# A change to a kernel

A Trainium2 kernel in raw Bass. Each change is traced through the code before it is run; then its result is given, and at the end why.

## The inputs

From the reference program:

~~~python
D_MODEL = 1024
BATCH = 1
SEQ = 128
DEPTH = 4
DEC_BATCH = 1
DEC_SEQ = 512
PAST_LEN = 128
GRID_W = 64
N_MIXERS = 4
HEAD_DIM = 64
N_HEADS = D_MODEL // HEAD_DIM
N_KV = N_HEADS // 4
GQA_GROUP = N_HEADS // N_KV
DIFF_HEADS = D_MODEL // (2 * HEAD_DIM)
POOL_WINDOWS = (2, 4, 8, 16)
POOL_GROUPS = len(POOL_WINDOWS)
POOL_CH = D_MODEL // POOL_GROUPS
WINDOW = 128
Q_BLOCK = 128
D_FF = ((8 * D_MODEL // 3 + 127) // 128) * 128
CONV_W = 3
ROPE_THETA = 10000.0
EPS = 1e-6
NEG = -1e30
N_POOL = (DEPTH + 3) // 4
N_GQA = (DEPTH + 2) // 4
N_DIFF = (DEPTH + 1) // 4
N_WIN = DEPTH // 4
kernel_name = "hybrid_dit_prefix_ctx_step"
F32 = jnp.float32
~~~

The reference program's inputs, by name, type and shape:

~~~text
x_prompt: float32 [1, 128, 1024]
x_sample: float32 [1, 512, 1024]
cache_gqa_k: float32 [1, 1, 128, 4, 64]
cache_gqa_v: float32 [1, 1, 128, 4, 64]
cache_diff_k: float32 [1, 1, 128, 8, 2, 64]
cache_diff_v: float32 [1, 1, 128, 8, 128]
cache_win_k: float32 [1, 1, 128, 4, 64]
cache_win_v: float32 [1, 1, 128, 4, 64]
c: float32 [1, 1024]
c_ctx: float32 [1024]
norm1_g: float32 [4, 1024]
norm2_g: float32 [4, 1024]
w_mod: float32 [4, 1024, 6144]
b_mod: float32 [4, 6144]
ffn_w_in: float32 [4, 1024, 5632]
ffn_conv_w: float32 [4, 3, 5632]
ffn_conv_b: float32 [4, 5632]
ffn_w_out: float32 [4, 2816, 1024]
pool_w: float32 [1, 4, 256, 256]
pool_scale: float32 [1, 1024]
gqa_w_qkv: float32 [1, 1024, 1536]
gqa_q_norm: float32 [1, 64]
gqa_k_norm: float32 [1, 64]
gqa_w_o: float32 [1, 1024, 1024]
diff_w_qkv: float32 [1, 1024, 3072]
diff_q_norm: float32 [1, 64]
diff_k_norm: float32 [1, 64]
diff_lambda_q1: float32 [1, 64]
diff_lambda_k1: float32 [1, 64]
diff_lambda_q2: float32 [1, 64]
diff_lambda_k2: float32 [1, 64]
diff_sub_norm: float32 [1, 128]
diff_w_o: float32 [1, 1024, 1024]
win_w_qkv: float32 [1, 1024, 1536]
win_q_norm: float32 [1, 64]
win_k_norm: float32 [1, 64]
win_sink: float32 [1, 16]
win_w_o: float32 [1, 1024, 1024]
~~~

## The kernel

This version passes the check below. Parts that the changes do not touch are left out, as marked.

~~~python
import math
from contextlib import ExitStack
import numpy as np
import concourse.bass as bass
from concourse import mybir
F32 = mybir.dt.float32
F32R = mybir.dt.float32r
ALU = mybir.AluOpType
ACT = mybir.ActivationFunctionType
AX_X = mybir.AxisListType.X
ds = bass.ds
P = 128
# ... lines 13 to 16 left out
DEPTH = 4
# ... lines 18 to 29 left out
KT = D_MODEL // P
NT = (SEQ + DEC_SEQ) // P
CTX0, LAT0 = 1, SEQ + 2
COLS = SEQ + DEC_SEQ + 4
TOK = SEQ + DEC_SEQ
HALF = TOK // 2
BANK = 512
UNITS = 8
UNIT = 512
FF_TILES = D_FF // P
ITERS = FF_TILES // 2
MOD_PASSES = 12
# ... lines 42 to 46 left out
MIX_CHUNKS = [1, 5, 8, 5]
QKV_CHUNKS = [0, 3, 6, 3]
FIRST_CHUNK = [sum(MIX_CHUNKS[:l]) + ITERS * l for l in range(DEPTH)]
FFN_CHUNK = [FIRST_CHUNK[l] + MIX_CHUNKS[l] for l in range(DEPTH)]
N_CHUNKS = FFN_CHUNK[-1] + ITERS
PLAIN = [sum(MIX_CHUNKS[:l]) + l for l in range(DEPTH)]
PRODUCTS = 7
# ... lines 54 to 58 left out
V_BMOD, V_N1, V_N2, V_CONV = 0, 48, 56, 64
V_LAYER = V_CONV + ITERS * 4 * 4
# ... lines 61 to 63 left out
V_ALL = V_SUM + 2
R_QN, R_KN, R_SUB, R_LAM, R_SINK = 0, 3 * DH, 6 * DH, 8 * DH, 12 * DH
R_ALL = R_SINK + HEADS
MOD_SH1, MOD_SC1, MOD_G1, MOD_SH2, MOD_SC2, MOD_G2 = (8 * i for i in range(6))
B_XT = 16512
B_H = B_XT + 4 * KT * COLS
B_W = B_H + 2 * 4 * KT * TOK
# ... lines 71 to 77 left out
class Steps:
    def __init__(self, eng, sem):
        self.eng, self.sem, self.n, self.loop = eng, sem, 0, 0
# ... lines 81 to 88 stand in the diff
    with ExitStack() as ctx:
        place = [B_C]
        def at(name, shape, dtype, offset):
            return nc.alloc_sbuf_tensor_at(name, shape, dtype, offset=offset)
# ... lines 93 to 97 left out
        def sem(name):
            return ctx.enter_context(nc.semaphore(name))
        def sems(name, n):
            return [sem(f"{name}{i}") for i in range(n)]
# ... lines 102 to 106 left out
        W = 4 * UNITS * UNIT
        w_stage = at("w_stage", [P, UNITS, UNIT], F32, B_W)
        w_hi = at("w_hi", [P, UNITS, UNIT], F32R, B_W + W)
        w_lo = at("w_lo", [P, UNITS, UNIT], F32R, B_W + 2 * W)
# ... lines 111 to 116 left out
        C = 4 * COLS + -4 * COLS % 32
        m_gap = at("m_gap", [P, 2, KT, 2 * P], F32, B_N)
        m_half = at("m_half", [P, KT, 2 * P], F32, B_N)
        B_U = B_N + M // 2
        u_raw = [at(f"u_raw{i}", [P, COLS], F32, B_U + i * C) for i in range(2)]
        conv = [at(f"conv{i}", [P, COLS], F32, B_U + (2 + i) * C) for i in range(2)]
# ... lines 123 to 129 stand in the diff
        h_f32 = at("h_f32", [P, KT, TOK], F32, B_T)
        t_lo = at("t_lo", [P, KT, TOK], F32R, B_T)
        t_hi = at("t_hi", [P, 2, 4, HALF], F32R, B_T + 4 * KT * TOK)
# ... lines 133 to 139 stand in the diff
        xs = [at(f"xs{i}", [P, COLS], F32, B_T + 4 * KT * TOK + i * C) for i in range(2)]
        assert B_NORM + 3 * C <= B_T + 4 * KT * TOK
        qkv = {3: at("qkv", [P, NT, 3 * UNIT], F32, B_N), 6: at("qkv_d", [P, NT, 6 * UNIT], F32, B_N)}
# ... lines 143 to 177 left out
        KQ_CACHE, KQ_KC, KQ_QC, KQ_Q = 4, 5, 6, 7
# ... lines 179 to 188 left out
        vec = const("vec_sb", [P, V_ALL])
# ... lines 190 to 197 left out
        part_z = const("part_z", [P, HALF])
# ... lines 199 to 220 left out
        psA = ctx.enter_context(nc.psum_tensor("psA", [P, 4, BANK], F32))
        psB = ctx.enter_context(nc.psum_tensor("psB", [P, 4, BANK], F32))
        s_small = sem("small_loaded")
        s_x = sems("x_loaded", 2)
        s_w = sems("w_loaded", 2)
# ... lines 226 to 231 left out
        s_kv_out = sem("kv_stored")
# ... lines 233 to 242 left out
        s_wlo = sem("w_lo_ready")
        s_wused = sem("w_used")
        s_wohi = sem("wo_hi_ready")
        s_wolo = sem("wo_lo_ready")
        s_mraw = sem("mod_rows_computed")
# ... lines 248 to 260 left out
        s_mh = sems("mod_half_loaded", 2)
        s_mg = sems("mod_gap_loaded", 2)
        s_pad = sem("u_edges_cleared")
        s_hf = sem("h_f32_ready")
# ... lines 265 to 271 stand in the diff
        s_ev = sem("products_copied")
        s_cv = sem("products_added")
        s_c22 = sem("last_half_added")
# ... lines 275 to 277 left out
        s_silu = sem("silu_done")
# ... lines 279 to 286 stand in the diff
        s_band = sem("band_ready")
# ... lines 288 to 335 left out
        SECOND = slice(LAT0 + HALF - SEQ, LAT0 + DEC_SEQ)
        A, B = slice(0, HALF), slice(HALF, TOK)
        LOW, HIGH = slice(0, 4), slice(4, KT)
        X_HI = (h_hi[:, LOW, A], h_hi[:, HIGH, A], t_hi[:, 1], t_hi[:, 0], h_hi[:, LOW, B], h_hi[:, HIGH, B], h_lo[:, LOW, B])
        X_LO = (h_lo[:, LOW, A], h_lo[:, HIGH, A], t_lo[:, HIGH, B], t_lo[:, LOW, A], t_lo[:, LOW, B], h_lo[:, HIGH, B],
                t_lo[:, HIGH, A])
        T_HI = (X_HI[3], X_HI[2], X_HI[4], X_HI[6])
        T_LO = (X_LO[3], X_LO[2], X_LO[4], X_LO[6])
# ... lines 344 to 353 stand in the diff
            return m + (1, 11, 21)[l]
        def gap_loads(l, m):
            return 2 * l + (m == MOD_PASSES - 1)
        def vcol(c, n=1):
            return vec[:, c:c + n] if isinstance(c, int) else vec[:, ds(c, n)]
# ... lines 359 to 363 left out
        NORMED = {0: []}
# ... lines 365 to 373 left out
        UNIT_AT = {(("c", h) if j == 0 else (h, j)): u for u, (h, j) in enumerate(UNITS_G)}
# ... lines 375 to 377 left out
        for g in range(KV_HEADS):
            first = UNIT_AT[GROUP * g, 1]
# ... lines 380 to 472 left out
        last = max(D_BC)
# ... lines 474 to 1336 left out
        def qkv_dve(dve, own, lo_w, l, entry_keys=None, entry_query=None):
# ... lines 1338 to 1673 left out
        def _(sp):
            def load_w(c, half, before):
                if before is not None:
                    sp.wait_ge(s_wlo, UNITS * before + UNITS // 2 * (half + 1))
                load_half(c, half)
            def load_half(c, half):
                n = UNITS // 2
                sp.dma_start(w_stage[:, half * n:(half + 1) * n, :],
                             t["weights"][ds(SOURCE.get(c, c) if isinstance(c, int) else c, 1), :, half * n * UNIT:(half + 1) * n * UNIT]
                             .rearrange("a p n -> (a p) n")).then_inc(s_w[half], 16)
            def load_wo(q):
                sp.dma_start(wo_stage[:, :, :],
                             t["w_out"][ds(q, 1), :, :].rearrange("a p n -> (a p) n")).then_inc(s_wo, 16)
# ... lines 1687 to 1695 left out
            def load_m_half(l, m, g):
                sp.dma_start(m_half[:, :, :],
                             t["w_mod"][ds(mod_pass(l, m), 1), :, g, :].rearrange("a p n -> (a p) n")
                             ).then_inc(s_mh[g], 16)
            def used_m_half(l, m, g):
                sp.wait_ge(s_mraw, mod_pass(l, m) * 2 + (g + 1))
# ... lines 1702 to 1720 left out
            for l in range(DEPTH):
                c0, o0 = FIRST_CHUNK[l], PLAIN[l]
# ... lines 1723 to 1735 stand in the diff
                        sp.dma_start(mask_raw[:, :, :].rearrange("p a n -> p (a n)"), t["mask"]).then_inc(s_mask, 16)
                    if l == 2:
                        for h in range(2):
                            sp.dma_start(k_cache_d[h][:, :], t["ck2"][:, h * P:(h + 1) * P]).then_inc(s_kc[h], 16)
                    else:
                        sp.dma_start(k_cache[:, :], t[f"ck{l}"]).then_inc(s_kvc, 16)
# ... lines 1742 to 1751 left out
                    for h in range(DIFF_HEADS if l == 2 else 0):
# ... lines 1753 to 1756 left out
                        sp.dma_start(v_cache_d[h % 2][:, :], t["cv2"][:, h * P:(h + 1) * P]).then_inc(s_vc[h % 2], 16)
                    sp.wait_ge(s_att[l], ATT_DONE[l])
                    if l == 2:
                        load_w(c0 + nq, 1, o0 + nq - 1)
                    sp.wait_ge(s_kv_out, 32 * l)
# ... lines 1762 to 1791 stand in the diff
                next_wo(0)
# ... lines 1793 to 1809 stand in the diff
        @block.gpsimd
        def _(pool):
# ... lines 1812 to 1824 left out
            for l in range(DEPTH):
# ... lines 1826 to 1848 left out
                for s in SLOTS_D if l == 2 else ():
                    if 0 <= s < len(UNITS_D):
# ... lines 1851 to 1856 left out
                        pool_own.wait()
                        pool.tensor_tensor(a, a, b, ALU.add).then_inc(s_p[l], 1)
                    for job in D_ST.get(s, ()):
                        n = ST_ORDER[job]
# ... lines 1861 to 1917 stand in the diff
                for n, (wp, xp) in enumerate(((w[0], x[0]), (w[0], x[1]), (w[1], x[0]))):
# ... lines 1919 to 1994 left out
            for l in range(DEPTH):
# ... lines 1996 to 2088 left out
                def product_u(it, p, q):
                    first = isinstance(it, int) and it == 1
                    if q == 0:
                        if first and p == 0:
                            pe.wait_ge(s_u, 4 * l + 2)
                        elif not first:
                            pe.wait_ge(s_ev, nth(l, it, p, 5, -5))
                    elif q == 1 or q == 3:
                        if not (first and p == 0):
                            pe.wait_ge(s_cv, nth(l, it, p, 2, -1 if q == 1 else 0))
                    else:
# ... lines 2100 to 2106 stand in the diff
                        for n, (w, x) in enumerate(((w_hi, X_HI), (w_hi, X_LO), (w_lo, X_HI))):
# ... lines 2108 to 2110 left out
                    ins.then_inc(s_su, 1)
                def out_pass(it, last=False):
# ... lines 2113 to 2125 left out
                    for d in range(KT):
# ... lines 2127 to 2133 left out
                        if d == 0 and more and not last:
                            pe.wait_ge(s_modok, mod_pass(l, it) + 1)
# ... lines 2136 to 2147 stand in the diff
                def ffn_iter(it):
                    for q in range(PRODUCTS):
# ... lines 2150 to 2152 left out
                    out_pass(it - 1)
# ... lines 2154 to 2160 stand in the diff
                    u_tile(ft)
                    if l == 0:
                        if ft == 2:
                            pe.wait_ge(s_modok, MOD_PASSES)
# ... lines 2165 to 2173 left out
                out_pass(ITERS - 1, True)
# ... lines 2175 to 2185 stand in the diff
                m = n - 1
                if n == 1:
                    act.wait_ge(s_mxxadd, d // 4 + 1)
                if second:
                    act.wait_ge(s_mxadd[l], d + 1)
# ... lines 2191 to 2197 stand in the diff
                act.activation(dst[:, :], xT[:, d, :], ACT.Square).then_inc(s_sq, 1)
# ... lines 2199 to 2222 left out
            for l in range(DEPTH):
                if l:
                    norm_act(2 * l)
                c0, o0 = FIRST_CHUNK[l], PLAIN[l]
                if l == 0:
                    pool_act(act, own, split_w, square)
                else:
# ... lines 2230 to 2236 stand in the diff
                        act.wait_ge(s_lam, 1)
# ... lines 2238 to 2242 left out
                    for c in range(nq):
                        for j in range(NT):
# ... lines 2245 to 2251 stand in the diff
                                entry_query()
                            if j < NT - 1:
                                act.wait_ge(s_qp[l], c * (NT - 1) + j + 1)
                            else:
                                act.wait_ge(s_wused, UNITS * (o0 + c + 1))
# ... lines 2257 to 2276 left out
                cf, oF = FFN_CHUNK[l], PLAIN[l] + MIX_CHUNKS[l]
# ... lines 2278 to 2288 left out
                def first_part(it, p):
                    if not (isinstance(it, int) and (it, p) == (1, 0)):
                        act.wait_ge(s_cv, nth(l, it, p, 2, -1))
                    taken(it, p, 0, part_y[:, :], psA[:, 3 * p, 0:HALF]).then_inc(s_ev, 1)
                def second_part(it, p):
                    act.wait_ge(s_conv, it * 4 + (4 * ITERS * l + 2 * p - 1))
                    taken(it, p, 2, u_raw[0][:, SECOND], psA[:, 3 * p, 0:HALF]).then_inc(s_ev, 1)
                def third_part(it, p):
                    if not (isinstance(it, int) and (it, p) == (1, 0)):
                        act.wait_ge(s_c22, nth(l, it, p, 1, 0))
                    taken(it, p, 3, part_z[:, :], psA[:, 2, 0:HALF]).then_inc(s_ev, 1)
                def fourth_part(it, p):
                    act.wait_ge(s_conv, it * 4 + (4 * ITERS * l + 2 * p))
                    taken(it, p, 4, u_raw[1][:, SECOND], psA[:, 3 * p, 0:HALF]).then_inc(s_ev, 1)
# ... lines 2303 to 2306 left out
                def conv_begin(it, ft, dst):
# ... lines 2308 to 2313 left out
                    else:
                        act.wait_ge(s_ev, nth(l, it, ft // 2, 5, 5))
                        act.wait_ge(s_c22, nth(l, it, ft // 2, 1, 1))
                    v = it * 16 + (l * V_LAYER + V_CONV + 4 * ft)
                    act.activation(dst[:, 1:COLS - 1], u_raw[ft % 2][:, 1:COLS - 1], ACT.Identity, bias=vcol(v + 3),
                                   scale=vcol(v + 1)).then_inc(s_cb, 1)
                def conv_first(it, ft):
# ... lines 2321 to 2342 stand in the diff
                def ghi(it, p, src=conv[0], dst=g_hi):
                    act.wait_ge(s_gate, it * 2 + (2 * ITERS * l + p + 1))
# ... lines 2345 to 2351 stand in the diff
                def wohi(it, f):
# ... lines 2353 to 2407 stand in the diff
                conv_first(0, 0)
# ... lines 2409 to 2433 stand in the diff
                fourth_part(it, 1)
# ... lines 2435 to 2441 left out
                if more:
                    for u in range(4):
# ... lines 2444 to 2450 stand in the diff
                        for u in range(4, UNITS):
                            split_next(u)
        @block.vector
        def _(dve):
# ... lines 2455 to 2459 left out
            def mod_bias(l, m, parts, count):
                dve.wait_ge(s_mod, count)
                sums = mod_sums[:, :, :]
                if len(parts.shape) == 5:
                    sums = sums.rearrange("p (a b) j -> p a b j", a=2)
# ... lines 2465 to 2561 left out
            def add_out(slot, d, gate, done, ps=psB):
                for i, (c, w) in enumerate(((CTX0, SEQ), (LAT0, DEC_SEQ))):
                    ins = dve.scalar_tensor_tensor(out=xT[:, d, c:c + w], in0=tokens(ps, slot)[i],
                                                   scalar=gate[:, d, i:i + 1], in1=xT[:, d, c:c + w],
                                                   op0=ALU.mult, op1=ALU.add)
                    if i == 0:
                        own(ins)
                ins.then_inc(done, 1)
# ... lines 2570 to 2573 left out
            for l in range(DEPTH):
                if l:
                    norm_dve(2 * l)
                o0 = PLAIN[l]
                md = mod[l % 2]
                if l == 0:
                    pool_dve(dve, own, lo_w, mod_raw_copy, mod_raw_bias)
                else:
                    cw = o0 + QKV_CHUNKS[l]
# ... lines 2583 to 2593 left out
                    for dt in range(KT):
                        dve.wait_ge(s_wused, UNITS * (cw + dt // 4) + 2 * (dt % 4) + 2)
                        add_out(dt % 2, dt, md[:, MOD_G1:MOD_G1 + KT, :], s_mxadd[l],
                                psA if l == 2 and dt == 0 else psB)
                        for u in (2 * (dt % 4), 2 * (dt % 4) + 1):
                            lo_w(u, UNITS * (cw + dt // 4 + 1) + u + 1)
# ... lines 2600 to 2605 stand in the diff
                    ins = dve.memset(b[:, COLS - 2:COLS], 0.0)
                    if b is u_raw[0]:
                        own(ins)
# ... lines 2609 to 2624 stand in the diff
                    dve.wait_ge(s_silu, it * 2 + (2 * ITERS * l + p + 1))
                    dve.wait_ge(s_conv, it * 4 + (4 * ITERS * l + 2 * p + 2))
                    n = COLS - 2
                    dve.tensor_tensor(dst[:, 1:1 + n], a[:, 1:1 + n], b[:, 1:1 + n], ALU.mult).then_inc(s_gate, 1)
# ... lines 2629 to 2648 stand in the diff
                    for o, c, w in SEGMENTS:
                        ins = dve.tensor_tensor(u_raw[0][:, c:c + w], psA[:, 1, o:o + w], part_y[:, o:o + w], ALU.add)
                    ins.then_inc(s_cv, 1)
                def add_second(it, p):
# ... lines 2653 to 2665 stand in the diff
                    mod_bias(l + 1, m, blocks[:, :, 0:8:7, :].rearrange("p a b (q j) -> p a b j q", q=4)[:, :, :, 0:2, :],
                             mod_pass(l, m) + 1)
                def to_first_half(it):
# ... lines 2669 to 2734 stand in the diff
                        mod_copy_ffn(0, 0, g, mod_taken(3, 2 * P * g))
# ... lines 2736 to 2742 left out
                own.loop = 0
# ... lines 2744 to 2752 stand in the diff
                out_add(it - 1, 0)
                gate(it, 1, conv[1], conv_last, conv[1])
# ... lines 2755 to 2783 left out
    weights = np.zeros((N_CHUNKS, P, UNITS * UNIT), np.float32)
# ... lines 2785 to 2798 left out
    vec = np.zeros((P, V_ALL), np.float32)
# ... lines 2800 to 2804 left out
        taps = np.concatenate([x["ffn_conv_w"][l], x["ffn_conv_b"][l][None]])
        taps = taps.reshape(4, 2, ITERS, 2, P).transpose(4, 2, 3, 1, 0)
# ... lines 2807 to 2810 left out
    vec[np.arange(0, P, 32), V_SUM] = 1.0
# ... lines 2812 to 2866 left out
~~~

## The check

Each version is built for the chip and then run in the instruction-level simulator with its race detector on. The run must end, and the outputs must be finite and agree with the reference within bounds. A version can fail by a data race, a semaphore race, a deadlock, NaN or inf, wrong values, a read of memory that it has not written, or a refusal by the build. The simulator fills memory that was never written with NaN and refuses most reads of bytes that still belong to an earlier tile.

## Change 1, to the kernel above

~~~diff
--- before.py
+++ after.py
@@ -81,8 +81,8 @@
     def __call__(self, ins):
         ins.then_inc(self.sem, 1)
         self.n += 1
-    def wait(self):
-        self.eng.wait_ge(self.sem, self.loop + self.n)
+    def wait(self, n=None):
+        self.eng.wait_ge(self.sem, self.loop + (self.n if n is None else n))
 def band_tiles(j):
     return list(range(max(1, j - 1), min(NT - 1, j + 1) + 1))
 def program(nc, t):
@@ -123,7 +123,6 @@
         B_G = B_U + 4 * C
         g_hi = at("g_hi", [P, 2, TOK], F32R, B_G)
         g_lo = at("g_lo", [P, 2, TOK], F32R, B_G + 8 * TOK)
-        w_sum_first = at("w_sum_first", [P, 2, UNIT], F32, B_G + 8 * TOK)
         part_y = at("part_y", [P, HALF], F32, B_G + 16 * TOK)
         B_T = B_N + 30720
         assert B_G + 16 * TOK + 4 * HALF <= B_T and B_T + 24 * 4 * HALF == B_C
@@ -133,7 +132,6 @@
         conv_last = at("conv_last", [P, COLS], F32, B_T)
         g_hi_last = at("g_hi_last", [P, 2, TOK], F32R, B_T + 4 * KT * TOK)
         g_lo_last = at("g_lo_last", [P, 2, TOK], F32R, B_T + 4 * KT * TOK + 8 * TOK)
-        w_sum = [at(f"w_sum{i}", [P, UNIT], F32, B_W + (1 + i) * W + 4 * (UNITS - 1) * UNIT) for i in range(2)]
         B_NORM = B_N + M + 8 * C
         sq_sum = at("sq_sum", [P, COLS], F32, B_NORM)
         sq = [at(f"sq{i}", [P, COLS], F32, B_NORM + (1 + i) * C) for i in range(2)]
@@ -265,7 +263,9 @@
         s_tp = sem("h_sums_ready")
         s_thi = sem("h_sums_hi_ready")
         s_tlo = sem("h_sums_lo_ready")
-        s_ss = sem("w_sums_ready")
+        s_pg = sems("product_w_loaded", 4)
+        s_pa = sems("product_sums_begun", 2)
+        s_pb = sems("product_sums_ended", 2)
         s_shi = sem("product_w_hi_ready")
         s_slo = sem("product_w_lo_ready")
         s_su = sem("product_done")
@@ -279,8 +279,8 @@
         s_gate = sem("gate_done")
         s_ghi = sem("g_hi_ready")
         s_g = sem("g_ready")
-        s_o = sems("ffn_out_computed", DEPTH)
-        s_oadd = sems("ffn_out_added", DEPTH)
+        s_o = sem("ffn_out_computed")
+        s_oadd = sem("ffn_out_added")
         s_mx = {0: sem("pool_out_computed")}
         s_mxadd = sems("mix_out_added", DEPTH)
         s_inv = sem("inv_count_broadcast")
@@ -344,10 +344,8 @@
         T_F32 = (h_f32[:, LOW, A], h_f32[:, HIGH, B], h_f32[:, LOW, B], h_f32[:, HIGH, A])
         def nth(l, it, p, each, more):
             return it * (2 * each) + (((ITERS - 1) * 2 * l + p - 2) * each + more)
-        def w_part(it, p, q):
-            if q == 2 or q == 3:
-                return w_sum_first[:, q - 2, :] if isinstance(it, int) and (it, p) == (1, 0) else w_sum[q - 2][:, :]
-            return w_stage[:, 4 * p + (0, 1, None, None, 2, 0, 3)[q], :]
+        GROUPS = ((0, 2), (2, 4), (4, 6), (6, 7))
+        W_GROUPS = len(GROUPS)
         def mod_pass(l, m):
             return m + MOD_PASSES * (l + 1)
         def half_loads(l, m):
@@ -1723,13 +1721,11 @@
                 if l == 0:
                     sp.wait_ge(s_mxadd[0], KT)
                     load_wo(0)
-                    load_w(c0 + 2, 0, 1)
-                    load_w(c0 + 2, 1, 1)
                     sp.dma_start(row[:, :], t["row"]).then_inc(s_small, 16)
                 else:
                     nq = QKV_CHUNKS[l]
                     kv = qkv[nq]
-                    sp.wait_ge(s_o[l - 1], KT * ITERS)
+                    sp.wait_ge(s_o, KT * ITERS * l)
                     sp.dma_start(rope_raw[:, :, :, :].rearrange("p a b n -> p (a b n)"),
                                  t["rope"]).then_inc(s_rope, 16)
                     if l == 3:
@@ -1762,30 +1758,46 @@
                     load_wo(ITERS * l)
                     if l < DEPTH - 1:
                         load_m_gap(mod_pass(l, 0))
-                    for c in (nq, nq + 1, nq + 2):
+                    for c in (nq, nq + 1):
                         load_w(c0 + c + 1, 0, o0 + c)
                         load_w(c0 + c + 1, 1, o0 + c)
+                cf, oF = FFN_CHUNK[l], PLAIN[l] + MIX_CHUNKS[l]
+                more = l < DEPTH - 1
+                def load_group(it, p, g):
+                    a, b = GROUPS[g]
+                    if isinstance(it, int) and (it, p) == (1, 0):
+                        sp.wait_ge(s_wlo, UNITS * oF + b)
+                    else:
+                        sp.wait_ge(s_slo, nth(l, it, p, W_GROUPS, g + 1 - W_GROUPS))
+                    u = 4 * p
+                    units = (slice(u, u + 2), slice(u, u + 4, 2), slice(u, u + 2), slice(u + 3, u + 4))[g]
+                    sp.dma_start(w_stage[:, a:b, :],
+                                 t["weights"][ds(it + cf, 1), :, :].rearrange("a p (u n) -> (a p) u n", n=UNIT)[:, units, :]
+                                 ).then_inc(s_pg[g], 16)
+                def next_wo(it):
+                    sp.wait_ge(s_wolo, it * 2 + (2 * ITERS * l + 2))
+                    load_wo(it + (ITERS * l + 1))
+                def ffn_loads(it, last=False):
+                    for g in range(W_GROUPS):
+                        load_group(it, 1, g)
+                    if more:
+                        used_m_half(l, it, 0)
+                        load_m_half(l, it, 1)
+                    if not last:
+                        next_wo(it)
+                        for g in range(W_GROUPS - 1):
+                            load_group(it + 1, 0, g)
+                        if more:
+                            used_m_half(l, it, 1)
+                            load_m_half(l, it + 1, 0)
+                        load_group(it + 1, 0, W_GROUPS - 1)
+                for g in range(W_GROUPS):
+                    load_group(1, 0, g)
                 if l == 0:
                     sp.wait_ge(s_mraw, 2 * (MOD_PASSES - 1))
                     load_m_half(0, 0, 0)
                     used_m_half(0, 0, 0)
                     load_m_half(0, 0, 1)
-                cf = FFN_CHUNK[l]
-                more = l < DEPTH - 1
-                def next_wo(it):
-                    sp.wait_ge(s_wolo, it * 2 + (2 * ITERS * l + 2))
-                    load_wo(it + (ITERS * l + 1))
-                def ffn_loads(it):
-                    for half in range(2):
-                        sp.wait_ge(s_slo, nth(l, it, half, PRODUCTS, PRODUCTS))
-                        load_half(it + (cf + 1), half)
-                        if half == 0 and more:
-                            used_m_half(l, it, 0)
-                            load_m_half(l, it, 1)
-                    if more:
-                        used_m_half(l, it, 1)
-                        load_m_half(l, it + 1, 0)
-                    next_wo(it)
                 if more:
                     used_m_half(l, 0, 1)
                     load_m_half(l, 1, 0)
@@ -1793,17 +1805,16 @@
                 ffn_loads(1)
                 with sp.Fori(2, ITERS - 1) as it:
                     ffn_loads(it)
+                ffn_loads(ITERS - 1, True)
                 if more:
                     for half in range(2):
-                        sp.wait_ge(s_slo, nth(l, ITERS - 1, half, PRODUCTS, PRODUCTS))
+                        sp.wait_ge(s_slo, nth(l, ITERS - 1, 1, W_GROUPS, 2 * half + 2))
                         load_half(cf + ITERS, half)
-                    used_m_half(l, ITERS - 1, 0)
-                    load_m_half(l, ITERS - 1, 1)
                     used_m_half(l, ITERS - 1, 1)
                     sp.wait_ge(s_g, 2 * ITERS * l + 2 * ITERS)
                     load_m_gap(mod_pass(l, MOD_PASSES - 1))
             for d in range(KT):
-                sp.wait_ge(s_oadd[DEPTH - 1], KT * (ITERS - 1) + d + 1)
+                sp.wait_ge(s_oadd, KT * (DEPTH * ITERS - 1) + d + 1)
                 sp.dma_start(t["yT"][:, d * COLS:(d + 1) * COLS], xT[:, d, :]).then_inc(s_y, 16)
             sp.wait_ge(s_y, 16 * KT)
             sp.wait_ge(s_kv_out, 32 * (DEPTH - 1))
@@ -1861,57 +1872,38 @@
                         d_taken(pool, "mix", s)
                         pool.tensor_tensor(rsd[:, n, :], msd[:, n, :], minus_half[:, 0:4], ALU.pow).then_inc(s_ors, 1)
                 norm_pow(2 * l + 1)
-                oF = PLAIN[l] + MIX_CHUNKS[l]
                 cf = FFN_CHUNK[l]
-                def h_sum(i, out, a, b):
+                def h_sum(i, out, a, b, op):
                     if i:
                         pool.wait_ge(s_tp, 4 * l + i)
-                    pool.tensor_tensor(out, a, b, ALU.subtract).then_inc(s_tp, 1)
+                    pool.tensor_tensor(out, a, b, op).then_inc(s_tp, 1)
                 def w_sums(it, p):
-                    first = isinstance(it, int) and it == 1
-                    pool.wait_ge(s_w[p], it * 16 + 16 * (cf + 1))
-                    if first and p == 0:
-                        pool.wait_ge(s_mraw, 2 * MOD_PASSES) if l == 0 else pool.wait_ge(s_kv_out, 32 * l)
-                    elif first:
-                        pool.wait_ge(s_wused, UNITS * oF + UNITS)
-                    else:
-                        pool.wait_ge(s_slo, nth(l, it, p, PRODUCTS, 4 - PRODUCTS))
-                    a11, _, a21, a22 = (w_stage[:, 4 * p + i, :] for i in range(4))
-                    s1, s2 = w_part(it, p, 3), w_part(it, p, 2)
-                    pool.tensor_tensor(s1, a21, a22, ALU.add).then_inc(s_ss, 1)
-                    pool.wait_ge(s_ss, nth(l, it, p, 4, 1))
-                    pool.tensor_tensor(s2, s1, a11, ALU.subtract).then_inc(s_ss, 1)
-                    pool.tensor_tensor(a21, a11, a21, ALU.subtract).then_inc(s_ss, 1)
-                def w_last_sum(it, p):
-                    pool.wait_ge(s_slo, nth(l, it, p, PRODUCTS, 1))
-                    pool.wait_ge(s_ss, nth(l, it, p, 4, 3))
-                    pool.tensor_tensor(w_stage[:, 4 * p, :], w_stage[:, 4 * p + 1, :], w_part(it, p, 2),
-                                       ALU.subtract).then_inc(s_ss, 1)
-                def last_half(it, p):
-                    pool.wait_ge(s_ev, nth(l, it, p, 5, 4))
-                    pool.tensor_tensor(u_raw[1][:, SECOND], u_raw[1][:, SECOND], part_z[:, :], ALU.add).then_inc(s_c22, 1)
+                    def begin(i, g):
+                        a, b = GROUPS[g]
+                        pool.wait_ge(s_pg[g], nth(l, it, p, 16, 16))
+                        pool.dma_start(w_stage[:, a:b, :],
+                                       t["weights"][it + cf:it + cf + 1, :, :]
+                                       .rearrange("a p (u n) -> (a p) u n", n=UNIT)[:, 4 * p + 2:4 * p + 4, :],
+                                       accum_op=ALU.add).then_inc(s_pa[i], 16)
+                    def end(i, out, src):
+                        pool.wait_ge(s_pa[i], nth(l, it, p, 16, 16))
+                        pool.dma_start(out, src, accum_op=ALU.add).then_inc(s_pb[i], 16)
+                    begin(0, 1)
+                    begin(1, 2)
+                    end(0, w_stage[:, 2, :], t["weights"][it + cf:it + cf + 1, :, (4 * p + 3) * UNIT:(4 * p + 4) * UNIT]
+                        .rearrange("a p n -> (a p) n"))
+                    end(1, w_stage[:, 5, :], w_stage[:, 4, :])
                 f11, f12, f21, f22 = (h_f32[:, k, c] for k in (LOW, HIGH) for c in (A, B))
+                w_sums(1, 0)
                 pool.wait_ge(s_hf, KT * l + KT)
-                h_sum(0, f11, f12, f11)
-                h_sum(1, f12, f22, f12)
-                w_sums(1, 0)
-                h_sum(2, f22, f22, f11)
-                w_last_sum(1, 0)
-                h_sum(3, f21, f21, f22)
+                h_sum(0, f11, f11, f12, ALU.subtract)
+                h_sum(1, f12, f22, f12, ALU.subtract)
+                h_sum(2, f22, f22, f11, ALU.add)
+                h_sum(3, f21, f22, f21, ALU.subtract)
                 w_sums(1, 1)
-                def sums(it):
-                    w_last_sum(it, 1)
-                    last_half(it, 0)
-                    w_sums(it + 1, 0)
-                    w_last_sum(it + 1, 0)
-                    last_half(it, 1)
-                    w_sums(it + 1, 1)
-                sums(1)
-                with pool.Fori(2, ITERS - 1) as it:
-                    sums(it)
-                w_last_sum(ITERS - 1, 1)
-                last_half(ITERS - 1, 0)
-                last_half(ITERS - 1, 1)
+                for it in range(2, ITERS):
+                    for p in range(2):
+                        w_sums(it, p)
         @block.tensor
         def _(pe):
             def product(outs, w, x, first, last):
@@ -2100,7 +2092,7 @@
                         pe.wait_ge(s_ev, nth(l, it, p, 5, {2: 1, 4: 2, 5: 3, 6: 4}[q]))
                     if first and p == 0 and q in (2, 3, 4, 6):
                         pe.wait_ge(s_tlo, 4 * l + {2: 2, 3: 1, 4: 3, 6: 4}[q])
-                    pe.wait_ge(s_slo, nth(l, it, p, PRODUCTS, q + 1))
+                    pe.wait_ge(s_slo, nth(l, it, p, W_GROUPS, q // 2 + 1))
                     bank = {1: 1, 3: 2, 5: 2}.get(q, 3 * p)
                     for k in range(4):
                         c = slice(k * P, (k + 1) * P)
@@ -2136,12 +2128,12 @@
                         if isinstance(it, int) and it == 0 and d < 2:
                             pe.wait_ge(s_u, 4 * l + 3 + d)
                         else:
-                            pe.wait_ge(s_oadd[l], it * KT + (d - 1))
+                            pe.wait_ge(s_oadd, it * KT + (KT * ITERS * l + d - 1))
                         for f in range(2):
                             ins = product(halves(psB, d % 2),
                                           (wo_hi[:, f, d * P:(d + 1) * P], wo_lo[:, f, d * P:(d + 1) * P]),
                                           (gh[:, f, :], gl[:, f, :]), f == 0, f == 1)
-                        ins.then_inc(s_o[l], 1)
+                        ins.then_inc(s_o, 1)
                     if more and not last:
                         pe.wait_ge(s_ev, nth(l, it + 1, 1 if ending else 0, 5, 5))
                         mod_ffn(l, it + 1, 1, mod_beside(3 if ending else 0))
@@ -2154,7 +2146,7 @@
                     for q in range(PRODUCTS):
                         product_u(it, 1, q)
                         if more and q == 2:
-                            pe.wait_ge(s_oadd[l], it * KT)
+                            pe.wait_ge(s_oadd, it * KT + KT * ITERS * l)
                             mod_ffn_sum(l, it, beside(0) + beside(1))
                 first_u_tiles()
                 for ft in (2, 3):
@@ -2175,11 +2167,11 @@
         @block.scalar
         def _(act):
             own = Steps(act, s_act)
-            def split_w(c, units, waits=None):
+            def split_w(n, units, waits=None):
                 for u in units:
                     if waits is not None:
                         act.wait_ge(s_wused, waits + u + 1)
-                    act.wait_ge(s_w[u // 4], c * 16 + 16)
+                    act.wait_ge(s_w[u // 4], n * 16 + 16)
                     act.activation(w_hi[:, u, :], w_stage[:, u, :], ACT.Copy).then_inc(s_whi, 1)
             def square(n, d):
                 l, second = n // 2, n % 2
@@ -2191,7 +2183,7 @@
                     if d == 0 and l:
                         act.wait_ge(s_kv_out, 32 * l)
                 else:
-                    act.wait_ge(s_oadd[l - 1], KT * (ITERS - 1) + d + 1)
+                    act.wait_ge(s_oadd, KT * (ITERS * l - 1) + d + 1)
                 if d >= 3:
                     act.wait_ge(s_sqsum, (KT - 2) * m + d - 2)
                 dst = sq_sum if d == 0 else sq[d % 2]
@@ -2230,7 +2222,7 @@
                     nq = QKV_CHUNKS[l]
                     kv = qkv[nq]
                     normed = {(p, j): (i, n) for i, (p, _, j, n) in enumerate(NORMED[l])}
-                    cw = c0 + nq
+                    cw = o0 + nq
                     def split_first(units):
                         split_w(cw, units)
                     if l == 2:
@@ -2245,7 +2237,7 @@
                             i = c * NT + j
                             between = {2: range(0, 4), 3: range(4, 6), 4: range(6, UNITS)} if c == 0 else {4: range(UNITS)}
                             if c < nq - 1:
-                                split_w(c0 + c + 1, between.get(j, ()), waits=UNITS * (o0 + c))
+                                split_w(o0 + c + 1, between.get(j, ()), waits=UNITS * (o0 + c))
                             if l != 2 and (c, j) == (2, 2):
                                 entry_keys()
                             if l != 2 and (c, j) == (2, NT - 1):
@@ -2321,22 +2313,21 @@
                     if not (isinstance(it, int) and it == 0 and ft < 2):
                         act.wait_ge(s_g, it * 2 + (2 * ITERS * l + ft // 2))
                     conv_begin(it, ft, conv[ft % 2])
-                def split_product(it, p, q):
+                def split_product(it, p, g):
+                    a, b = GROUPS[g]
                     if isinstance(it, int) and (it, p) == (1, 0):
-                        act.wait_ge(s_wused, UNITS * oF + q + 1)
+                        act.wait_ge(s_wused, UNITS * oF + b)
                     else:
-                        act.wait_ge(s_su, nth(l, it, p, PRODUCTS, q + 1 - PRODUCTS))
-                    act.wait_ge(s_w[p], it * 16 + 16 * (cf + 1))
-                    if 2 <= q <= 5:
-                        act.wait_ge(s_ss, nth(l, it, p, 4, {2: 2, 3: 1, 4: 3, 5: 4}[q]))
-                    act.activation(w_hi[:, q, :], w_part(it, p, q), ACT.Copy).then_inc(s_shi, 1)
+                        act.wait_ge(s_su, nth(l, it, p, PRODUCTS, b - PRODUCTS))
+                    act.wait_ge((s_pg[0], s_pb[0], s_pb[1], s_pg[3])[g], nth(l, it, p, 16, 16))
+                    act.activation(w_hi[:, a:b, :], w_stage[:, a:b, :], ACT.Copy).then_inc(s_shi, 1)
                 def split_h(i):
                     act.wait_ge(s_tp, 4 * l + (1, 3, 2, 4)[i])
                     if i < 2:
                         act.wait_ge(s_h, KT * (2 * l + 1))
                     else:
                         act.wait_ge(s_wused, UNITS * (oF + 1))
-                    act.activation(T_HI[i], T_F32[i], ACT.Copy).then_inc(s_thi, 1)
+                    act.activation(T_HI[i], T_F32[i], ACT.Copy, scale=-1.0 if i == 1 else 1.0).then_inc(s_thi, 1)
                 def silu(it, p, dst=conv[0]):
                     act.wait_ge(s_conv, it * 4 + (4 * ITERS * l + 2 * p + 1))
                     act.activation(dst[:, 1:COLS - 1], dst[:, 1:COLS - 1], ACT.Silu).then_inc(s_silu, 1)
@@ -2345,7 +2336,7 @@
                     if dst is g_hi_last:
                         act.wait_ge(s_su, 2 * PRODUCTS * (ITERS - 1) * l + 2 * PRODUCTS * (ITERS - 1))
                     elif p == 0 and not (isinstance(it, int) and it == 0):
-                        act.wait_ge(s_o[l], it * KT)
+                        act.wait_ge(s_o, it * KT + KT * ITERS * l)
                     for o, c, w in ((0, CTX0, SEQ), (SEQ, LAT0, DEC_SEQ)):
                         ins = act.activation(dst[:, p, o:o + w], src[:, c:c + w], ACT.Copy)
                     ins.then_inc(s_ghi, 1)
@@ -2353,55 +2344,47 @@
                     act.wait_ge(s_wo, it * 16 + 16 * (ITERS * l + 1))
                     act.activation(wo_hi[:, f, :], wo_stage[:, f, :], ACT.Copy).then_inc(s_wohi, 1)
                 def split_next(u):
-                    if u < PRODUCTS:
-                        act.wait_ge(s_su, 2 * PRODUCTS * (ITERS - 1) * l + PRODUCTS * (2 * ITERS - 3) + u + 1)
-                    else:
-                        act.wait_ge(s_slo, 2 * PRODUCTS * (ITERS - 1) * l + PRODUCTS * (2 * ITERS - 2))
-                    act.wait_ge(s_w[u // 4], 16 * (cf + ITERS + 1))
+                    act.wait_ge(s_su, nth(l, ITERS - 1, 1, PRODUCTS, min(u + 1, PRODUCTS)))
+                    act.wait_ge(s_w[u // 4], 16 * (oF + 2))
                     act.activation(w_hi[:, u, :], w_stage[:, u, :], ACT.Copy).then_inc(s_whi, 1)
                 def to_first_half(it):
-                    if isinstance(it, int) and it == 1:
+                    first = isinstance(it, int) and it == 1
+                    if first:
                         evac(3)
                     else:
                         fifth_part(it - 1, 1)
                     conv_first(it - 1, 3)
+                    if first:
+                        split_h(2)
+                    split_product(it, 0, 3)
                     first_part(it, 0)
                     silu(it - 1, 1)
-                    if isinstance(it, int) and it == 1:
-                        split_h(2)
-                    split_product(it, 0, 6)
+                    if first:
+                        split_h(3)
+                    second_part(it, 0)
                     split_product(it, 1, 0)
+                    ghi(it - 1, 1)
+                    third_part(it, 0)
+                    fourth_part(it, 0)
                     split_product(it, 1, 1)
-                    ghi(it - 1, 1)
-                    second_part(it, 0)
-                    if isinstance(it, int) and it == 1:
-                        split_h(3)
-                    split_product(it, 1, 2)
-                    third_part(it, 0)
-                    split_product(it, 1, 3)
-                    fourth_part(it, 0)
-                    split_product(it, 1, 4)
-                    split_product(it, 1, 5)
                     conv_first(it, 0)
                     fifth_part(it, 0)
                     conv_first(it, 1)
+                    split_product(it, 1, 2)
                 def ffn_iter(it):
                     to_first_half(it)
-                    split_product(it, 1, 6)
+                    split_product(it, 1, 3)
                     silu(it, 0)
                     ghi(it, 0)
+                    first_part(it, 1)
                     wohi(it, 0)
-                    first_part(it, 1)
                     split_product(it + 1, 0, 0)
-                    split_product(it + 1, 0, 1)
                     wohi(it, 1)
                     second_part(it, 1)
+                    third_part(it, 1)
+                    split_product(it + 1, 0, 1)
+                    fourth_part(it, 1)
                     split_product(it + 1, 0, 2)
-                    third_part(it, 1)
-                    split_product(it + 1, 0, 3)
-                    fourth_part(it, 1)
-                    split_product(it + 1, 0, 4)
-                    split_product(it + 1, 0, 5)
                     conv_first(it, 2)
                 evac(0)
                 evac(1)
@@ -2409,25 +2392,22 @@
                 conv_first(0, 1)
                 silu(0, 0)
                 split_product(1, 0, 0)
-                split_product(1, 0, 1)
                 wohi(0, 0)
                 wohi(0, 1)
-                split_product(1, 0, 2)
-                split_product(1, 0, 3)
+                split_h(0)
+                split_product(1, 0, 1)
                 ghi(0, 0)
-                split_h(0)
                 evac(2)
                 conv_first(0, 2)
-                split_product(1, 0, 4)
-                split_product(1, 0, 5)
                 split_h(1)
+                split_product(1, 0, 2)
                 ffn_iter(1)
                 with act.Fori(2, ITERS - 1) as it:
                     ffn_iter(it)
                 it = ITERS - 1
                 to_first_half(it)
                 first_part(it, 1)
-                split_product(it, 1, 6)
+                split_product(it, 1, 3)
                 silu(it, 0)
                 second_part(it, 1)
                 third_part(it, 1)
@@ -2444,7 +2424,7 @@
                         split_next(u)
                 act.wait_ge(s_wo, 16 * (ITERS * l + it + 1))
                 for half in range(2):
-                    act.wait_ge(s_o[l], it * KT - KT // 2 * (1 - half))
+                    act.wait_ge(s_o, KT * (ITERS * l + it) - KT // 2 * (1 - half))
                     c = slice(half * UNIT, (half + 1) * UNIT)
                     act.activation(wo_hi[:, :, c], wo_stage[:, :, c], ACT.Copy).then_inc(s_wohi, 1)
                     if half == 0 and more:
@@ -2600,6 +2580,8 @@
                 if l:
                     dve.wait_ge(s_kv_out, 32 * l)
                 norm_dve(2 * l + 1)
+                taps = vec[:, l * V_LAYER + V_CONV + 16:(l + 1) * V_LAYER].rearrange("p (i f c) -> p i f c", f=4, c=4)[:, :, 1:4:2, 0:3]
+                own(dve.tensor_scalar(taps, taps, -1.0, None, op0=ALU.mult))
                 for b in u_raw:
                     own(dve.memset(b[:, 0:1], 0.0))
                     own(dve.memset(b[:, LAT0 - 1:LAT0], 0.0))
@@ -2609,16 +2591,21 @@
                 ins.then_inc(s_pad, 1)
                 own.wait()
                 more = l < DEPTH - 1
-                def convolve(it, ft, dst, between=None):
+                def conv_left(it, ft, dst):
                     dve.wait_ge(s_cb, it * 4 + (4 * ITERS * l + ft + 1))
-                    u = u_raw[ft % 2]
                     v = it * 16 + (l * V_LAYER + V_CONV + 4 * ft)
                     n = COLS - 2
-                    own(dve.scalar_tensor_tensor(out=dst[:, 1:1 + n], in0=u[:, 0:n], scalar=vcol(v),
+                    own(dve.scalar_tensor_tensor(out=dst[:, 1:1 + n], in0=u_raw[ft % 2][:, 0:n], scalar=vcol(v),
                                                  in1=dst[:, 1:1 + n], op0=ALU.mult, op1=ALU.add))
-                    own.wait()
-                    dve.scalar_tensor_tensor(out=dst[:, 1:1 + n], in0=u[:, 2:2 + n], scalar=vcol(v + 2),
+                    return own.n
+                def conv_right(it, ft, dst, step):
+                    v = it * 16 + (l * V_LAYER + V_CONV + 4 * ft)
+                    n = COLS - 2
+                    own.wait(step)
+                    dve.scalar_tensor_tensor(out=dst[:, 1:1 + n], in0=u_raw[ft % 2][:, 2:2 + n], scalar=vcol(v + 2),
                                              in1=dst[:, 1:1 + n], op0=ALU.mult, op1=ALU.add).then_inc(s_conv, 1)
+                def convolve(it, ft, dst):
+                    conv_right(it, ft, dst, conv_left(it, ft, dst))
                 def conv_end(it, ft):
                     convolve(it, ft, conv[ft % 2])
                 def gate(it, p, a=conv[0], b=conv[1], dst=conv[0]):
@@ -2629,20 +2616,23 @@
                 def glo(it, p, src=conv[0], hi=g_hi, dst=g_lo):
                     dve.wait_ge(s_gate, it * 2 + (2 * ITERS * l + p + 1))
                     dve.wait_ge(s_ghi, it * 2 + (2 * ITERS * l + p + 1))
-                    if isinstance(it, int) and (it, p) == (0, 0):
-                        dve.wait_ge(s_ss, 8 * (ITERS - 1) * l + 4)
-                        dve.wait_ge(s_slo, nth(l, 1, 0, PRODUCTS, 4))
                     for o, c, w in ((0, CTX0, SEQ), (SEQ, LAT0, DEC_SEQ)):
                         ins = dve.tensor_tensor(dst[:, p, o:o + w], src[:, c:c + w], hi[:, p, o:o + w].bitcast(F32), ALU.subtract)
                     ins.then_inc(s_g, 1)
-                def product_lo(it, p, q):
-                    dve.wait_ge(s_shi, nth(l, it, p, PRODUCTS, q + 1))
-                    dve.tensor_tensor(w_lo[:, q, :], w_part(it, p, q), w_hi[:, q, :].bitcast(F32),
+                def product_lo(it, p, g):
+                    a, b = GROUPS[g]
+                    dve.wait_ge(s_shi, nth(l, it, p, W_GROUPS, g + 1))
+                    dve.tensor_tensor(w_lo[:, a:b, :], w_stage[:, a:b, :], w_hi[:, a:b, :].bitcast(F32),
                                       ALU.subtract).then_inc(s_slo, 1)
                 def h_sum_lo(i):
                     dve.wait_ge(s_tp, 4 * l + (3, 4, 2, 4)[i])
                     dve.wait_ge(s_thi, 4 * l + i + 1)
-                    dve.tensor_tensor(T_LO[i], T_F32[i], T_HI[i].bitcast(F32), ALU.subtract).then_inc(s_tlo, 1)
+                    if i == 1:
+                        ins = dve.scalar_tensor_tensor(out=T_LO[i], in0=T_F32[i], scalar=-1.0, in1=T_HI[i].bitcast(F32),
+                                                       op0=ALU.mult, op1=ALU.subtract)
+                    else:
+                        ins = dve.tensor_tensor(T_LO[i], T_F32[i], T_HI[i].bitcast(F32), ALU.subtract)
+                    ins.then_inc(s_tlo, 1)
                 def add_first(it, p):
                     dve.wait_ge(s_su, nth(l, it, p, PRODUCTS, 2))
                     dve.wait_ge(s_ev, nth(l, it, p, 5, 1))
@@ -2653,13 +2643,16 @@
                     dve.wait_ge(s_su, nth(l, it, p, PRODUCTS, 6))
                     dve.wait_ge(s_ev, nth(l, it, p, 5, 2))
                     dve.tensor_tensor(u_raw[0][:, SECOND], psA[:, 2, 0:HALF], u_raw[0][:, SECOND], ALU.add).then_inc(s_cv, 1)
+                def last_half(it, p):
+                    dve.wait_ge(s_ev, nth(l, it, p, 5, 4))
+                    dve.tensor_tensor(u_raw[1][:, SECOND], u_raw[1][:, SECOND], part_z[:, :], ALU.add).then_inc(s_c22, 1)
                 def wolo(it, f):
                     dve.wait_ge(s_wohi, it * 2 + (2 * ITERS * l + f + 1))
                     dve.tensor_tensor(wo_lo[:, f, :], wo_stage[:, f, :], wo_hi[:, f, :].bitcast(F32),
                                       ALU.subtract).then_inc(s_wolo, 1)
                 def out_add(it, d):
-                    dve.wait_ge(s_o[l], it * KT + (d + 1))
-                    add_out(d % 2, d, md[:, MOD_G2:MOD_G2 + KT, :], s_oadd[l])
+                    dve.wait_ge(s_o, it * KT + (KT * ITERS * l + d + 1))
+                    add_out(d % 2, d, md[:, MOD_G2:MOD_G2 + KT, :], s_oadd)
                 def next_lo(u):
                     lo_w(u, UNITS * (PLAIN[l] + MIX_CHUNKS[l] + 1) + u + 1)
                 def mod_bias_beside(m):
@@ -2669,66 +2662,62 @@
                     first = isinstance(it, int) and it == 1
                     conv_end(it - 1, 2)
                     conv_end(it - 1, 3)
-                    gate(it - 1, 1)
                     if first:
                         h_sum_lo(2)
-                    product_lo(it, 0, 6)
-                    product_lo(it, 1, 0)
+                    gate(it - 1, 1)
+                    product_lo(it, 0, 3)
                     add_first(it, 0)
-                    glo(it - 1, 1)
-                    product_lo(it, 1, 1)
                     if first:
                         h_sum_lo(3)
-                    product_lo(it, 1, 2)
-                    product_lo(it, 1, 3)
-                    product_lo(it, 1, 4)
+                    glo(it - 1, 1)
+                    product_lo(it, 1, 0)
+                    last_half(it, 0)
                     if first and l == 0:
                         mod_bias(1, 0, psA[:, 3, :].rearrange("p (i q j) -> p i j q", i=4, q=4)[:, :, 0:2, :], mod_pass(0, 0) + 1)
                     add_second(it, 0)
-                    product_lo(it, 1, 5)
+                    product_lo(it, 1, 1)
                     conv_end(it, 0)
-                    conv_end(it, 1)
                 def ffn_iter(it):
                     to_first_half(it)
                     out_add(it - 1, 0)
+                    step = conv_left(it, 1, conv[1])
+                    out_add(it - 1, 1)
+                    conv_right(it, 1, conv[1], step)
+                    out_add(it - 1, 2)
                     gate(it, 0)
-                    out_add(it - 1, 1)
-                    out_add(it - 1, 2)
-                    product_lo(it, 1, 6)
                     out_add(it - 1, 3)
+                    out_add(it - 1, 4)
                     if more:
                         mod_copy_ffn(l, it, 0, mod_taken(3))
-                    for d in range(4, KT):
-                        out_add(it - 1, d)
+                    out_add(it - 1, 5)
+                    product_lo(it, 1, 2)
+                    out_add(it - 1, 6)
+                    out_add(it - 1, 7)
                     if more:
                         mod_copy_ffn(l, it, 1, mod_taken(0))
+                    product_lo(it, 1, 3)
                     glo(it, 0)
                     wolo(it, 0)
                     product_lo(it + 1, 0, 0)
                     add_first(it, 1)
-                    product_lo(it + 1, 0, 1)
                     wolo(it, 1)
-                    product_lo(it + 1, 0, 2)
-                    product_lo(it + 1, 0, 3)
                     if more:
                         mod_bias_beside(it)
-                    product_lo(it + 1, 0, 4)
+                    product_lo(it + 1, 0, 1)
+                    last_half(it, 1)
                     add_second(it, 1)
-                    product_lo(it + 1, 0, 5)
+                    product_lo(it + 1, 0, 2)
                 conv_end(0, 0)
                 conv_end(0, 1)
                 gate(0, 0)
                 product_lo(1, 0, 0)
-                product_lo(1, 0, 1)
                 wolo(0, 0)
                 wolo(0, 1)
+                h_sum_lo(0)
+                product_lo(1, 0, 1)
+                glo(0, 0)
+                h_sum_lo(1)
                 product_lo(1, 0, 2)
-                product_lo(1, 0, 3)
-                glo(0, 0)
-                h_sum_lo(0)
-                product_lo(1, 0, 4)
-                product_lo(1, 0, 5)
-                h_sum_lo(1)
                 if l == 0:
                     dve.wait_ge(s_mraw, 2 * MOD_PASSES + 2)
                     for g in range(2):
@@ -2744,9 +2733,12 @@
                 own.n = own_before + per * (ITERS - 3)
                 it = ITERS - 1
                 to_first_half(it)
+                product_lo(it, 1, 2)
+                conv_end(it, 1)
+                product_lo(it, 1, 3)
                 gate(it, 0)
-                product_lo(it, 1, 6)
                 add_first(it, 1)
+                last_half(it, 1)
                 add_second(it, 1)
                 convolve(it, 2, conv[1])
                 convolve(it, 3, conv_last)
~~~

### Trace

1. The hunks in order, without judgement.
- `Steps.wait` takes an optional count.
- `w_sum_first` and `w_sum` go (aliases over `g_lo` and over slot 7 of `w_hi`/`w_lo`).
- `s_ss` goes; `s_pg` (4), `s_pa` (2) and `s_pb` (2) come; `s_o` and `s_oadd` become single counters.
- `w_part` goes; `GROUPS` = slots 0-1, 2-3, 4-5, 6 of `w_stage`.
- SP: plain loads of chunk cf+1 go; `load_group` and a new `ffn_loads` order come.
- Pool: weight sums become accumulating DMAs; signs of `h_sum` change; `last_half` moves to DVE; Python loops replace `Fori`.
- PE: waits on `s_slo` per group; `s_o`/`s_oadd` with a layer base.
- Act: plain chunk numbers in `split_w`; grouped `split_product`; a scale of -1 in `split_h(1)`; new orders.
- DVE: odd taps negated in `vec`; split convolution; grouped `product_lo`; new orders.

2. Algebra. Group 1 loads units 0 and 2 of the half and adds units 2 and 3, then unit 3 again into slot 2: slot 2 = W0+W2+W3, slot 3 = W2+W3. Group 2 gives slot 4 = W0+W2 and slot 5 = W1+W3+slot 4, the sum of all four. Is that the same product scheme? With a21=-W2 and a22=-W3, S3 = W0+W2 and S4 = W0+W1+W2+W3, while slots 2 and 3 are -S2 and -S1. The operands then need -T1 (`h_sum(0, f11, f11, f12, ALU.subtract)` gives it), -T2 (`scale=-1.0 if i == 1` gives it from f22+f11), T3, and +T4 with stored W3 (`h_sum(3, f21, f22, f21, ALU.subtract)`). The second row comes out negated, and `1:4:2, 0:3` negates the three taps of odd tiles but not the bias. The signs agree.

3. Taps. D_FF = 2816, so ITERS = 11, and the slice holds (11-1)*16 = 160 columns, matching i=10, f=4, c=4. Iteration 0 uses plain tiles and is excluded. Can Act read an old centre tap? The negation carries `own`, and `own.wait()` after the pad clears waits for it; the odd-tile `conv_begin` of iteration 1 waits on `s_c22`, which DVE raises later. Ordered.

4. In-place sums. `t_lo` and `h_f32` share B_T. `h_sum_lo(0)` overwrites f11 after `s_tp` 3, the last reader being `h_sum(2)`; f22 goes after 4, f12 after 2, and f21 after 4. Each also waits for its `s_thi`. `h_sum_lo(1)` computes -f22 minus the high part, as the scaled copy requires. No overwrite is early.

5. Accumulating DMAs. The Trainium skill (DMA page) requires waiting for the earlier DMA's semaphore before another access to accumulated bytes, and accumulation only from GpSimd. `begin` waits `s_pg[g]`, `end` waits `s_pa[i]`, and Act waits `s_pb`. The first product has nth(0,1,0,16,16) = 32-32+16 = 16, one load. Each semaphore has one DMA in flight: the next group load waits on `s_slo` for that group. The copy of slot 4 into slot 5 precedes `s_pb[1]`. Closed.

6. Plain loads. For l=0, cf = 1 and oF = 1; `load_group(1, 0, g)` waits `UNITS * oF + b`, i.e. 10, 12, 14, 15. For l=1, nq=3, the loop over `(nq, nq + 1)` now ends at c0+5 = cf. The next layer's first chunk is plain number oF+1, and `split_next` waits `16 * (oF + 2)`. Counts agree.

7. Split convolution. `conv_left` returns `own.n`; an `out_add` may raise the counter afterwards, and `own.wait(step)` asks only for the earlier value. Both increments come from DVE, which the Trainium skill calls strict FIFO. The right half therefore follows the left.

8. Prologue at l=0. Act runs `split_product(1, 0, 0..2)` with `s_pg[0]` at 16, which SP loads without any wait on the output weights. DVE runs `wolo(0, 0)` and `wolo(0, 1)`, so `s_wolo` = 2, and SP's `next_wo(0)` waits 0*2+0+2 = 2. Passes.

9. SP's `ffn_loads(1)`. Groups (1,1,g) wait `s_slo` ≥ nth(0,1,1,4,g-3) = g+1, i.e. 1 to 4. The fourth comes from `product_lo(1, 0, 3)` in `to_first_half(1)`. After the m loads SP executes `next_wo(1)`: `sp.wait_ge(s_wolo, it * 2 + (2 * ITERS * l + 2))`, i.e. `s_wolo` ≥ 4. Only then comes `load_group(2, 0, 0)`, the third load on `s_pg[0]`: (1,0) brings 16, (1,1) brings 32, (2,0) brings 48.

10. Can `s_wolo` reach 4 first? DVE's `ffn_iter(1)` ends with `wolo(it, 0)`, `product_lo(it + 1, 0, 0)`, `add_first(it, 1)`, `wolo(it, 1)`. The first `wolo` makes 3. `product_lo(2, 0, 0)` waits `s_shi` ≥ nth(0,2,0,4,1) = 16-8+1 = 9, the first group of product (2,0). That increment is Act's `split_product(2, 0, 0)`, which waits `s_pg[0]` ≥ nth(0,2,0,16,16) = 64-32+16 = 48.

11. The ring is: SP at `next_wo(1)` needs `wolo(1, 1)`; DVE is held before it by `product_lo(2, 0, 0)`; that needs Act's `split_product(2, 0, 0)`; that needs `load_group(2, 0, 0)`, which stands behind `next_wo(1)` on SP. Act closes it a second time: its order is `wohi(it, 0)`, `split_product(it + 1, 0, 0)`, `wohi(it, 1)`, and `wolo(1, 1)` waits `s_wohi` ≥ 4, which is that `wohi(1, 1)`.

12. Is there another source of the fourth `s_wolo`? The base of 2*ITERS = 22 per layer equals two per iteration over 11 iterations, so no spare increment exists. Is there another source for `s_pg[0]`? Only `load_group` raises it. The removed `ffn_loads` called `next_wo(it)` last, after both `load_half` calls for it+1, so no such ring existed there. The ring stands.

13. Remaining places. PE waits `q // 2 + 1`, which maps product 6 to group 4, and the final half loads wait for groups 2 and 4: consistent. The PE body is partly left out, but no PE line can release the ring, since its members are SP, Act and DVE waits in printed program order.

14. Forecast: one certain fault, met in layer 0, iteration 1, on every schedule. SP, Act and DVE wait on each other for ever. No earlier race or wrong value was found in the printed lines.

Verdict before the run: it deadlocks (chance of passing: 4 in 100).

### Result

The version deadlocked.

~~~text
DeadlockException: Deadlock detected!
simulate(): machine quiescent with 8 timeline(s) still parked — deadlock:
  Core 0: ACT waits for SP, SP waits for DVE, DVE waits for ACT.
  The program has branches, so an instruction said to be still to come may never run.
  Core 0: ACT is stuck at I-15629 (Activation, kernel.py:2323): product_w_loaded0 (Sem154) is 32 and must be >= 48. SP I-270 (DMACopy, kernel.py:1774) would add 16, but comes 1 instruction after I-268, where SP is stuck; 21 more instructions would add to it.
  Core 0: SP is stuck at I-268 (DMACopy, kernel.py:1683): wo_lo_ready (Sem130) is 3 and must be >= 4. DVE I-20247 (TensorTensor, kernel.py:2651) would add 1, but comes 4 instructions after I-20241, where DVE is stuck; 28 more instructions would add to it.
  Core 0: DVE is stuck at I-20241 (TensorTensor, kernel.py:2625): product_w_hi_ready (Sem162) is 8 and must be >= 9. ACT I-15629 (Activation, kernel.py:2323) would add 1, but ACT is stuck at it; 87 more instructions would add to it.
  Core 0: PL is stuck at I-1044 (DMACopy, kernel.py:1884): product_w_loaded1 (Sem155) is 32 and must be >= 48. SP I-272 (DMACopy, kernel.py:1774) would add 16, but comes 2 instructions after I-268, where SP is stuck; 21 more instructions would add to it.
  Core 0: PE is stuck at I-3471 (EventSemaphore, just before kernel.py:2100): products_copied (Sem165) is 6 and must be >= 7. ACT I-15634 (Activation, kernel.py:2280) would add 1, but comes 3 instructions
~~~

## Trying a fix

Steps 9 to 11 found this ring: SP holds at `wo_lo_ready` 3 of 4, DVE at `product_w_hi_ready` 8 of 9, ACT at `product_w_loaded0` 32 of 48. The repair must issue `load_group(it + 1, 0, 0)` before `next_wo(it)`; placing `next_wo` last restores its former position.

~~~diff
--- before.py
+++ after.py
@@ -1785,5 +1785,4 @@
                         load_m_half(l, it, 1)
                     if not last:
-                        next_wo(it)
                         for g in range(W_GROUPS - 1):
                             load_group(it + 1, 0, g)
@@ -1792,4 +1791,5 @@
                             load_m_half(l, it + 1, 0)
                         load_group(it + 1, 0, W_GROUPS - 1)
+                        next_wo(it)
                 for g in range(W_GROUPS):
                     load_group(1, 0, g)
~~~

The next product's group loads wait only for `product_lo(it, 1, g)`, which DVE runs before `wolo(it, 0)`, so ACT and DVE can reach `wolo(it, 1)`. The new output weights are first needed by `wohi(it + 1, 0)`, well behind. Counts and space stay the same. The remaining risk lies in the last iteration and later layers, which the run never reached, and where left-out PE lines decide when `used_m_half` passes. Chance of passing: 80 in 100.

The patched version passed the check.

The run confirms the cure through all layers in the simulator; the patched version was not run on a chip. "The repair must issue" is too strong: moving both `wohi(it, 1)` and `wolo(it, 1)` ahead of product (it + 1, 0)'s first group also breaks the ring. `next_wo` need only follow that group's load; putting it last gives up the change's earlier output-weight load. No run tested the other hunks alone.

## Why change 1 failed

The deciding rule, from the code and the message: each engine passes its waits in program order, so an increment that stands behind a wait cannot come before that wait passes. Before the change, both `load_half` calls for the next chunk preceded `next_wo(it)`, so no load that DVE or Act needed on the way to `wolo(it, 1)` stood behind it. A chip would hang too: the Trainium skill's hang page names unsatisfiable semaphore waits as a cause.

The trace in hindsight. The forecast was right. Steps 9 to 11 decided it, and their thresholds recount correctly. Step 12 also holds. Recounted, a detail of step 10 is false: it says that DVE's `ffn_iter(1)` ends with the four calls it lists, but `mod_bias_beside(it)`, `product_lo(it + 1, 0, 1)`, `last_half(it, 1)`, `add_second(it, 1)` and `product_lo(it + 1, 0, 2)` follow `wolo(it, 1)`; the ring is not touched by this. Step 3's "Iteration 0 uses plain tiles" and step 13's view of PE lean on left-out lines. The first result settles that the prologue's `next_wo(0)` passes. It does not settle the sign algebra or the DMA sums of steps 2 to 5, since that run stopped too soon; the patched version keeps those lines unchanged and passed, outputs and race detector included.

To carry over. When the instructions of an engine, its DMA issues included, are reordered or split into finer groups, check for each of its waits that the awaited increment does not need, through the other engines' program order, an instruction that stands later on that same engine.
